# Chunked GLA attention: diagonal and distance-one (level s = 1) scores computed as elementwise products summed per head by a two-column matmul, with the fill schedule and semaphores adapted

A Trainium2 kernel in raw Bass, reviewed for correctness before it was run.

## The reference

~~~python
import jax, jax.numpy as jnp
from jax import lax
import numpy as np
D_MODEL = 1024
BATCH = 1
SEQ = 1024
DEPTH = 1
D_PLE = 256
GLA_HEADS = 4
GLA_DK = 64
GLA_DV = 128
GLA_KEY = GLA_HEADS * GLA_DK
GLA_VAL = GLA_HEADS * GLA_DV
GLA_GATE_RANK = 16
GLA_GATE_NORM = 16.0
GLA_CHUNK = 64
POOL_WINDOWS = (2, 4, 8, 16)
POOL_GROUPS = len(POOL_WINDOWS)
POOL_WIDTH = D_MODEL - GLA_VAL
POOL_GC = POOL_WIDTH // POOL_GROUPS
D_MIX = GLA_VAL + POOL_WIDTH
D_IN = 2 * GLA_KEY + 2 * GLA_VAL + GLA_GATE_RANK + POOL_WIDTH
D_FF = ((8 * D_MODEL + 3 * 256 - 1) // (3 * 256)) * 256
EPS = 1e-6
kernel_name = "hybrid_gla_multiscale_pool_block"
def rmsnorm(x, g):
    xf = x.astype(jnp.float32)
    y = xf * lax.rsqrt(jnp.mean(xf * xf, axis=-1, keepdims=True) + EPS)
    return (y * g.astype(jnp.float32)).astype(x.dtype)
def gla_chunked(q, k, v, gk):
    B, T, H, DK = q.shape
    DV = v.shape[-1]
    C = GLA_CHUNK
    N = T // C
    def to_chunks(a):
        return a.astype(jnp.float32).reshape(B, N, C, H, a.shape[-1]).transpose(1, 0, 3, 2, 4)
    qc = to_chunks(q) * (DK ** -0.5)
    kc = to_chunks(k)
    vc = to_chunks(v)
    bc = jnp.cumsum(to_chunks(gk), axis=3)
    mask = jnp.tril(jnp.ones((C, C), dtype=bool))[:, :, None]
    def step(S, inp):
        qi, ki, vi, bi = inp
        diff = bi[:, :, :, None, :] - bi[:, :, None, :, :]
        decay = jnp.exp(jnp.where(mask, diff, -jnp.inf))
        attn = jnp.einsum('bhid,bhjd,bhijd->bhij', qi, ki, decay)
        o = jnp.einsum('bhij,bhjv->bhiv', attn, vi) + \
            jnp.einsum('bhid,bhdv->bhiv', qi * jnp.exp(bi), S)
        b_last = bi[:, :, -1, :]
        S = jnp.exp(b_last)[..., None] * S + jnp.einsum(
            'bhjd,bhjv->bhdv', ki * jnp.exp(b_last[:, :, None, :] - bi), vi)
        return S, o
    S0 = jnp.zeros((B, H, DK, DV), jnp.float32)
    _, o = lax.scan(step, S0, (qc, kc, vc, bc))
    return o.transpose(1, 0, 3, 2, 4).reshape(B, T, H, DV)
def multiscale_pool(u, w_pool, pool_scale):
    B, T, _ = u.shape
    uf = u.astype(jnp.float32).reshape(B, T, POOL_GROUPS, POOL_GC)
    cs = jnp.cumsum(uf, axis=1)
    t = jnp.arange(T)
    outs = []
    for gi, w in enumerate(POOL_WINDOWS):
        c = cs[:, :, gi]
        prev = jnp.pad(c, ((0, 0), (w, 0), (0, 0)))[:, :T]
        cnt = jnp.minimum(t + 1, w).astype(jnp.float32)[None, :, None]
        outs.append((c - prev) / cnt - uf[:, :, gi])
    pooled = jnp.stack(outs, axis=2)
    y = jnp.einsum('btgc,gcd->btgd', pooled, w_pool.astype(jnp.float32))
    y = y.reshape(B, T, POOL_WIDTH) * pool_scale.astype(jnp.float32)
    return y.astype(u.dtype)
def setup_inputs(seed: int = 0) -> dict:
    key = jax.random.key(seed)
    ks = jax.random.split(key, 20)
    f32 = jnp.float32
    def nrm(k, shape, fan_in):
        return jax.random.normal(k, shape, f32) * (fan_in ** -0.5)
    def gain(k, shape):
        return 1.0 + 0.02 * jax.random.normal(k, shape, f32)
    return {
        "x": jax.random.normal(ks[0], (BATCH, SEQ, D_MODEL), f32),
        "p": jax.random.normal(ks[1], (DEPTH, BATCH, SEQ, D_PLE), f32),
        "ln_mix": gain(ks[2], (DEPTH, D_MODEL)),
        "w_in": nrm(ks[3], (DEPTH, D_MODEL, D_IN), D_MODEL),
        "w_gate_lr": nrm(ks[4], (DEPTH, GLA_GATE_RANK, GLA_KEY), GLA_GATE_RANK),
        "b_gate": 0.1 * jax.random.normal(ks[5], (DEPTH, GLA_KEY), f32),
        "gla_norm": gain(ks[6], (DEPTH, GLA_DV)),
        "w_pool": nrm(ks[7], (DEPTH, POOL_GROUPS, POOL_GC, POOL_GC), POOL_GC),
        "pool_scale": gain(ks[8], (DEPTH, POOL_WIDTH)),
        "w_out": nrm(ks[9], (DEPTH, D_MIX, D_MODEL), D_MIX),
        "ln_ffn": gain(ks[10], (DEPTH, D_MODEL)),
        "w_ffn_gate": nrm(ks[11], (DEPTH, D_MODEL, D_FF), D_MODEL),
        "w_ffn_up": nrm(ks[12], (DEPTH, D_MODEL, D_FF), D_MODEL),
        "w_ffn_down": nrm(ks[13], (DEPTH, D_FF, D_MODEL), D_FF),
        "ln_ple": gain(ks[14], (DEPTH, D_MODEL)),
        "w_ple_gate": nrm(ks[15], (DEPTH, D_MODEL, D_MODEL), D_MODEL),
        "w_ple_proj": nrm(ks[16], (DEPTH, D_PLE, D_MODEL), D_PLE),
        "ln_final": gain(ks[17], (D_MODEL,)),
    }
def reference(x, p, ln_mix, w_in, w_gate_lr, b_gate, gla_norm, w_pool, pool_scale,
              w_out, ln_ffn, w_ffn_gate, w_ffn_up, w_ffn_down, ln_ple, w_ple_gate,
              w_ple_proj, ln_final):
    B, T, _ = x.shape
    splits = np.cumsum([GLA_KEY, GLA_KEY, GLA_VAL, GLA_VAL, GLA_GATE_RANK]).tolist()
    h = x
    for i in range(DEPTH):
        a = rmsnorm(h, ln_mix[i])
        z = a @ w_in[i]
        q, k, v, g_out, g_lr, u = jnp.split(z, splits, axis=-1)
        gk = jax.nn.log_sigmoid((g_lr @ w_gate_lr[i] + b_gate[i]).astype(jnp.float32)) / GLA_GATE_NORM
        o = gla_chunked(q.reshape(B, T, GLA_HEADS, GLA_DK),
                        k.reshape(B, T, GLA_HEADS, GLA_DK),
                        v.reshape(B, T, GLA_HEADS, GLA_DV),
                        gk.reshape(B, T, GLA_HEADS, GLA_DK))
        o = rmsnorm(o, gla_norm[i]).reshape(B, T, GLA_VAL).astype(h.dtype)
        o = o * jax.nn.silu(g_out)
        y_pool = multiscale_pool(u, w_pool[i], pool_scale[i])
        mix = jnp.concatenate([o, y_pool], axis=-1) @ w_out[i]
        h = h + mix
        f = rmsnorm(h, ln_ffn[i])
        h = h + (jax.nn.silu(f @ w_ffn_gate[i]) * (f @ w_ffn_up[i])) @ w_ffn_down[i]
        e = rmsnorm(h, ln_ple[i])
        h = h + jax.nn.sigmoid(e @ w_ple_gate[i]) * (p[i].astype(h.dtype) @ w_ple_proj[i])
    return rmsnorm(h, ln_final)
_drawn_inputs = setup_inputs
def setup_inputs(seed=0):
    import zlib
    import numpy as np
    out = dict(_drawn_inputs(seed))
    spreads = {}
    factors = {'ln_mix': 3.132,
     'b_gate': 3.434,
     'gla_norm': 66.372,
     'pool_scale': 59.291,
     'ln_ffn': 13.971,
     'ln_ple': 200.0,
     'ln_final': 23.755,
     'w_ple_gate': 24.136,
     'p': 8.0,
     'w_ple_proj': 8.0}
    for name, (base, spread) in spreads.items():
        noise = np.random.default_rng([zlib.crc32(name.encode()), seed]).standard_normal(out[name].shape)
        drawn = base * np.exp(spread * noise) if base else spread * noise
        out[name] = __import__('jax').numpy.asarray(drawn.astype(out[name].dtype))
    for name, factor in factors.items():
        out[name] = (out[name] * factor).astype(out[name].dtype)
    return out
~~~

## The kernel before

This version passed the check below.

Parts that the change does not touch are left out, as marked.

~~~python
from contextlib import ExitStack
import concourse.bass as bass
from concourse import mybir
F32 = mybir.dt.float32
F32R = mybir.dt.float32r
U32 = mybir.dt.uint32
ALU = mybir.AluOpType
ACT = mybir.ActivationFunctionType
P = 128
T = 1024
D = 1024
KT = D // P
TC = 512
NC = T // TC
C = 128
NCH = T // C
HEADS, DK, DV = 4, 64, 128
KEY, VAL = HEADS * DK, HEADS * DV
KP = KEY // P
RANK = 16
PLE = 256
FF = 2816
BW = 256
BT = BW // P
WINDOWS = (2, 4, 8, 16)
NG = len(WINDOWS)
EPS = 1e-6
LEVELS = (64, 32, 16, 8, 4, 2, 1)
GROUPS = FF // BW
KB = 1024
OFF_V, OFF_G, OFF_LR = 2 * KEY, 2 * KEY + VAL, 2 * KEY + 2 * VAL
OFF_U = OFF_LR + RANK
Z_Q, Z_K, Z_V, Z_U, Z_G = 0, 2, 4, 8, 12
BLOCKS_IN = [(OFF_LR, 1), (KEY, 2), (0, 2), (OFF_U, 2), (OFF_U + BW, 2), (OFF_V, 2), (OFF_V + BW, 2), (OFF_G, 2),
             (OFF_G + BW, 2)]
NB = len(BLOCKS_IN)
BLOCK_AT = [sum(KT * P * tiles for _, tiles in BLOCKS_IN[:b]) for b in range(NB + 1)]
Z_OF = {2: Z_Q, 3: Z_U, 4: Z_U + 2, 7: Z_G, 8: Z_G + 2}
FILLS_AFTER = {(1, 3): [("gate", n) for n in range(4)], (2, 3): [("dec", n) for n in range(4)]}
for _j in range(4):
    FILLS_AFTER[3, _j] = [("diag", 2 * _j), ("diag", 2 * _j + 1)]
for _lev in range(len(LEVELS)):
    for _half in range(2):
        _at = (3 + (_lev + 1) // 2, 2 * ((_lev + 1) % 2) + _half)
        FILLS_AFTER[_at] = FILLS_AFTER.get(_at, []) + [(_lev, 2 * _half), (_lev, 2 * _half + 1)]
for _j in range(4):
    FILLS_AFTER[7, _j] = ([("kt", 2 * _j), ("kt", 2 * _j + 1)] if _j < 2 else [("kv", 2 * _j - 4), ("kv", 2 * _j - 3)]
                          ) + [("y", 2 * _j), ("y", 2 * _j + 1)]
FILLS_AFTER[8, 0] = [("o", n) for n in range(4)]
FILLS_AFTER[8, 1] = [("o", n) for n in range(4, 8)]
FILLS_AFTER[8, 2] = [("ot", n) for n in range(4)]
FILLS_AFTER[9, 0] = [("ot", n) for n in range(4, 8)]
NORM_FILLS = 2 * NC
FILL = {}
for _key in sorted(FILLS_AFTER):
    for _fill in FILLS_AFTER[_key]:
        FILL[_fill] = NORM_FILLS + len(FILL)
F_MIX_END = NORM_FILLS + len(FILL)
def const_rows():
    import numpy as np
    ident = np.eye(P, dtype=np.float32)
    tri = np.triu(np.ones((P, P), np.float32)) / 16.0
    masks = []
    for s in LEVELS:
        m = np.zeros((P, P // (2 * s), s), np.float32)
        for j in range(P):
            if j % (2 * s) < s:
                m[j, j // (2 * s), :] = 1.0
        masks.append(m.reshape(P, P // 2))
    inv = np.tile(1.0 / np.arange(1, 17, dtype=np.float32), (P, 1))
    return np.ascontiguousarray(np.concatenate([ident, tri] + masks + [inv], axis=1))
def hybrid_block(nc, x_t, p_t, gains_in, w_in, w_gate_lr, b_gate, w_pool, w_out, w_ffn_gate, w_ffn_up,
                 w_ffn_down, w_ple_gate, w_ple_proj, consts, out):
    ctx = ExitStack()
    with ctx:
# ... lines 76 to 108 left out
        state = at("state", [P, NCH, KP, DV], H0)
        k_tok = at("k_tok", [P, NCH, KEY], H0 + 8 * KB)
        o_tok = at("o_tok", [P, 2, NCH, KP, DV], H0 + 16 * KB)
        slot_at = [W0, W0 + 24 * KB, A0]
        w_raw = [at(f"w_raw{s}", [P, KT * BW], o) for s, o in enumerate(slot_at)]
        w_hi = [at(f"w_hi{s}", [P, KT * BW], o + 8 * KB, F32R) for s, o in enumerate(slot_at)]
        w_lo = [at(f"w_lo{s}", [P, KT * BW], o + 16 * KB, F32R) for s, o in enumerate(slot_at)]
        small = [S0]
        def sm(name, shape, dt=F32):
            t = at(name, shape, small[0], dt)
            n = 4
# ... lines 120 to 122 left out
            return t
        rms_all = sm("rms_all", [P, T])
        sums = sm("sums", [P, T])
        ident = sm("ident", [P, P])
        ones = sm("ones", [P, P])
        gains_all = sm("gains_all", [P, 4 * KT + NG + 1])
        gains = gains_all[:, 0:4 * KT].rearrange("p (n k) -> p n k", k=KT)
        g_pool, g_gla = gains_all[:, 4 * KT:4 * KT + NG], gains_all[:, 4 * KT + NG:4 * KT + NG + 1]
        stat = sm("stat", [P, 4, KT])
        o_sq = at("o_sq", [P, 2, TC], S0 + 4 * KB)
        squares = at("squares", [P, 2, TC], small[0])
        w_pl = sm("w_pl", [P, NG, P])
        masks = sm("masks", [P, len(LEVELS), P // 2])
        inv_t = sm("inv_t", [P, 16])
        head_t = sm("head_t", [P, 16])
        last = sm("last", [P, KP, NCH])
        o_stat = sm("o_stat", [P, 3, NCH * HEADS])
        assert small[0] <= nc.sbuf_usable_end, small[0]
        pb = [ctx.enter_context(nc.psum_tensor(f"pb{i}", [P, TC], F32)) for i in range(8)]
        def sem(name):
            return ctx.enter_context(nc.semaphore(name))
        class Ring:
            def __init__(self, name, first):
                self.filled, self.drained, self.first = sem(name + "_filled"), sem(name + "_drained"), first
            def bank(self, n):
                return pb[self.first + n % 4]
            def claim(self, n):
                if not isinstance(n, int) or n >= 4:
                    nc.tensor.wait_ge(self.drained, n - 3)
        def u_in(b):
            return 6 + 4 * (b - 2)
        U_OUT = u_in(NB)
        U_FFN = U_OUT + 16
        U_PLE = U_FFN + 8 * GROUPS
        F_NORM1, F_NORM2 = 0, F_MIX_END
        F_DOWN = F_NORM2 + NORM_FILLS
        F_NORM3 = F_DOWN + 16 * GROUPS
        F_NORM4 = F_NORM3 + NORM_FILLS
        proj, aux = Ring("proj", 0), Ring("aux", 4)
        w_landed = [sem(f"w_landed{s}") for s in range(3)]
        w_hi_ready = [sem(f"w_hi_ready{s}") for s in range(3)]
        w_lo_ready = [sem(f"w_lo_ready{s}") for s in range(3)]
        x_landed = [sem(f"x_landed{n}") for n in range(16)]
        small_landed, ident_landed, gate_w_landed, mixer_landed, p_landed = (
            sem("small_landed"), sem("ident_landed"), sem("gate_w_landed"), sem("mixer_landed"), sem("p_landed"))
        x_back, out_stored = [sem(f"x_back{k}") for k in range(KT)], sem("out_stored")
        ones_ready, lr_ones = sem("ones_ready"), sem("lr_ones")
        first_hi, first_lo = sem("first_hi"), sem("first_lo")
        x_hi_done, x_lo_done, x_sq, x_sum = sem("x_hi_done"), sem("x_lo_done"), sem("x_sq"), sem("x_sum")
        root_ready, recip_ready, diag_ready = sem("root_ready"), sem("recip_ready"), sem("diag_ready")
        soft_ready, log_ready, last_ready = sem("soft_ready"), sem("log_ready"), sem("last_ready")
        diff_ready, exp_ready, scaled_ready, exp_b_ready, q_ready = (
            sem("diff_ready"), sem("exp_ready"), sem("scaled_ready"), sem("exp_b_ready"), sem("q_ready"))
        kv_step, silu_ready = sem("kv_step"), sem("silu_ready")
        window_step, window_ready, pooled_ready = sem("window_step"), sem("window_ready"), sem("pooled_ready")
        y_hi, y_lo = sem("y_hi"), sem("y_lo")
        o_squared, o_var, o_root, o_recip, o_scaled, o_hi, o_lo = (
            sem("o_squared"), sem("o_var"), sem("o_root"), sem("o_recip"), sem("o_scaled"), sem("o_hi"), sem("o_lo"))
        f_hi_done, f_lo_done, f_sq, f_sum = sem("f_hi_done"), sem("f_lo_done"), sem("f_sq"), sem("f_sum")
        gate_silu, gu_ready, gu_hi_ready, gu_lo_ready = (
            sem("gate_silu"), sem("gu_ready"), sem("gu_hi_ready"), sem("gu_lo_ready"))
        e_hi_done, e_lo_done, e_sq, e_sum = sem("e_hi_done"), sem("e_lo_done"), sem("e_sq"), sem("e_sum")
        p_hi_done, p_lo_done, ple_sig, h_final, y_sq, y_sum, h_gained, y_first, y_second = (
            sem("p_hi_done"), sem("p_lo_done"), sem("ple_sig"), sem("h_final"), sem("y_sq"), sem("y_sum"), sem("h_gained"),
            sem("y_first"), sem("y_second"))
        block = ctx.enter_context(nc.Block())
        def in_tile(b, j):
            return (j % 2, j // 2) if b == NB - 1 else (j // 2, j % 2)
        def out_tile(n):
            return (n % 2, n // 2) if n < 4 else (n // NC, n % NC)
        OUT_AT = {out_tile(n): n for n in range(16)}
        def pair_order(n, half):
            return 4 * (n // 2) + 2 * half + n % 2
        def ple_tile(n):
            return (n // NC, n % NC) if n < 12 else (6 + n % 2, (n - 12) // 2)
        def both(c):
            return slice(c * TC, (c + 1) * TC)
        def slot_of(b):
            return b % 2, b // 2
        S_GATE, S_UP, S_DOWN = 1, 0, 2
        FFN_USE = {S_UP: 7, S_GATE: 6, S_DOWN: 0}
# ... lines 204 to 208 left out
        def _(sp):
# ... lines 210 to 221 left out
            for n in range(16):
# ... lines 223 to 226 left out
                if n == 7:
                    block_load(1)
                    sp.dma_start(ident[:], consts[:, 0:P]).then_inc(ident_landed, 16)
            block_load(2)
            sp.dma_start(tri[:], consts[:, P:2 * P]).then_inc(gate_w_landed, 16)
# ... lines 232 to 241 left out
            def residual(k):
                sp.dma_start(h[:, k, :], x_t[k]).then_inc(x_back[k], 16)
            sp.wait_ge(aux.filled, FILL["o", 7] + 1)
            for k in range(KT // 2):
                residual(k)
# ... lines 247 to 271 left out
                    sp.dma_start(out[k][:, both(c)], h[:, k, both(c)]).then_inc(out_stored, 16)
            sp.wait_ge(out_stored, 16 * NC * KT)
        @block.gpsimd
        def _(pool):
            def lo_half(s, n, size):
                pool.wait_ge(w_hi_ready[s], n + 1)
                nc.gpsimd.tensor_tensor(w_lo[s][:, 0:size], w_raw[s][:, 0:size], w_hi[s][:, 0:size].bitcast(F32),
                                        ALU.subtract).then_inc(w_lo_ready[s], 1)
            nc.gpsimd.memset(ones[:], 1.0).then_inc(ones_ready, 1)
            nc.gpsimd.memset(lr[:], 1.0).then_inc(lr_ones, 1)
            steps = [0]
            def joined():
                pool.wait_ge(window_step, steps[0])
            def windowed(g):
                pool.wait_ge(proj.drained, u_in(3) + 2 * (g + 1))
                if g:
                    pool.wait_ge(pooled_ready, 2 * g)
                src = z[:, Z_U + g, :]
                for d in range(g + 1):
                    sh, dst = 1 << d, window[:, d % 2, :]
                    if d:
                        joined()
                    nc.gpsimd.tensor_tensor(dst[:, sh:T], src[:, sh:T], src[:, 0:T - sh], ALU.add).then_inc(window_step, 1)
                    nc.gpsimd.tensor_copy(dst[:, 0:sh], src[:, 0:sh]).then_inc(window_step, 1)
                    steps[0] += 2
                    src = dst
                joined()
                w = WINDOWS[g]
                nc.gpsimd.tensor_tensor(head_t[:, 0:w], src[:, 0:w], inv_t[:, 0:w], ALU.mult).then_inc(window_ready, 1)
            def block_lo(b):
                s, n = slot_of(b)
                lo_half(s, n, KT * (P * BLOCKS_IN[b][1] if b < NB else BW))
            block_lo(0)
            half = KT * BW // 2
# ... lines 306 to 329 left out
            for n in range(16):
                total, sq = sums[:, both(n // KT)], squares[:, n % 2, :]
                pool.wait_ge(e_sq, n + 1)
                if n % KT == 0:
                    nc.gpsimd.tensor_copy(total, sq).then_inc(e_sum, 1)
                else:
                    pool.wait_ge(e_sum, n)
                    nc.gpsimd.tensor_tensor(total, total, sq, ALU.add).then_inc(e_sum, 1)
            for b in range(4):
                lo_half(2, GROUPS + b, 2 * BW)
# ... lines 340 to 347 left out
        def _(act):
# ... lines 349 to 389 left out
            block_hi(2)
            act.wait_ge(aux.drained, FILL["gate", 3] + 1)
            nc.scalar.activation(soft[:], pre[:], ACT.Abs).then_inc(soft_ready, 1)
            act.wait_ge(soft_ready, 1)
# ... lines 394 to 396 left out
            block_hi(3)
            def exp_diff(lev):
                act.wait_ge(diff_ready, 2 * (lev + 1) if lev < len(LEVELS) else 2 * len(LEVELS) + 1)
                nc.scalar.activation(scaled[:, lev % 2, :], scaled[:, lev % 2, :], ACT.Exp).then_inc(exp_ready, 1)
            exp_diff(0)
            act.wait_ge(aux.drained, FILL["dec", 3] + 1)
            nc.scalar.activation(last[:], decay[:].rearrange("p a (t c) -> p a t c", c=C)[:, :, :, C - 1], ACT.Exp
                                 ).then_inc(last_ready, 1)
            exp_diff(1)
            for b in range(4, 7):
                block_hi(b)
                exp_diff(2 * b - 6)
                exp_diff(2 * b - 5)
            block_hi(7)
            act.wait_ge(aux.filled, FILL[len(LEVELS) - 1, 3] + 1)
            nc.scalar.activation(scaled[:, 0, :], decay[:].rearrange("p a t -> p (a t)"), ACT.Exp).then_inc(exp_b_ready, 1)
            def silu_unit(b, j):
                act.wait_ge(proj.drained, u_in(b) + j + 1)
                m, c = in_tile(b, j)
                g = z[:, Z_OF[b] + m, both(c)]
                nc.scalar.activation(g, g, ACT.Silu).then_inc(silu_ready, 1)
            def square_o(f):
                act.wait_ge(aux.drained, FILL["o", f] + 1)
                if f >= 2:
                    act.wait_ge(o_squared, f - 1)
# ... lines 422 to 434 left out
            def mix_hi_y(c):
                act.wait_ge(aux.drained, FILL["y", 7] + 1)
                act.wait_ge(proj.filled, u_in(8) + 2 * c + 2)
                nc.scalar.copy(mix_hi[:, HEADS:KT, both(c)], z[:, Z_U:Z_U + NG, both(c)]).then_inc(y_hi, 1)
            def mix_hi_o(c):
                for hd in range(HEADS):
                    act.wait_ge(aux.drained, FILL["ot", 4 * c + hd] + 1)
                    nc.scalar.copy(mix_hi[:, hd, both(c)], gated[:, hd, both(c)]).then_inc(o_hi, 1)
            silu_unit(8, 0)
# ... lines 444 to 526 left out
        def _(dve):
            V = nc.vector
# ... lines 529 to 532 left out
            def norm_diag(norm, c):
# ... lines 534 to 537 left out
                V.tensor_tensor(sums[:, both(c)].rearrange("p (t c) -> p t c", c=P),
                                ident[:].unsqueeze(1).broadcast_to([P, 4, P]),
                                r.unsqueeze(2).broadcast_to([P, 4, P]), ALU.mult).then_inc(diag_ready, 1)
            def norm_take(f0, c):
                f = f0 + 2 * c + 1
# ... lines 543 to 607 left out
            lr_unit(3, 1)
            tile_unit(4, Z_K, 1)
            tile_unit(5, Z_K + 1, 1)
            flat_b = decay[:].rearrange("p a t -> p (a t)")
            flat_k = z[:, Z_K:Z_K + KP, :].rearrange("p a t -> p (a t)")
            flat_q = z[:, Z_Q:Z_Q + KP, :].rearrange("p a t -> p (a t)")
            def halves(ap, s):
                v = ap.rearrange("p (n s) -> p n s", s=2 * s)
                return v[:, :, 0:s], v[:, :, s:2 * s]
            def level_diff(lev):
                s = LEVELS[lev]
                left, right = halves(flat_b, s)
                ref = flat_b.rearrange("p (n s) -> p n s", s=2 * s)[:, :, s - 1:s].broadcast_to([P, KP * T // (2 * s), s])
                o_left, o_right = halves(scaled[:, lev % 2, :], s)
                V.tensor_tensor(o_left, ref, left, ALU.subtract).then_inc(diff_ready, 1)
                V.tensor_tensor(o_right, right, ref, ALU.subtract).then_inc(diff_ready, 1)
            def level_scale(lev):
                s = LEVELS[lev]
                dve.wait_ge(exp_ready, lev + 1)
                o_left, o_right = halves(scaled[:, lev % 2, :], s)
                V.tensor_tensor(o_left, o_left, halves(flat_k, s)[0], ALU.mult).then_inc(scaled_ready, 1)
                V.scalar_tensor_tensor(out=o_right, in0=halves(flat_q, s)[1], scalar=DK ** -0.5, in1=o_right,
                                       op0=ALU.mult, op1=ALU.mult).then_inc(scaled_ready, 1)
            def k_diff():
                b4 = decay[:].rearrange("p a (t c) -> p (a t) c", c=C)
                V.tensor_tensor(scaled[:, 1, :].rearrange("p (n c) -> p n c", c=C),
                                b4[:, :, C - 1:C].broadcast_to([P, KP * NCH, C]), b4, ALU.subtract
                                ).then_inc(diff_ready, 1)
            def k_scale():
                dve.wait_ge(exp_ready, len(LEVELS) + 1)
                V.tensor_tensor(flat_k, flat_k, scaled[:, 1, :], ALU.mult).then_inc(scaled_ready, 1)
            kv_steps = [0]
            def drain(kind, n):
                f = FILL[kind, n]
                dve.wait_ge(aux.filled, f + 1)
                bank = aux.bank(f)[:]
                if kind == "gate":
                    i = V.tensor_copy(pre[:, 2 * n:2 * n + 2, :], bank.rearrange("p (t n) -> p t n", t=2))
                elif kind == "dec":
                    if n == 0:
                        dve.wait_ge(aux.filled, f + 4)
                    i = V.tensor_copy(decay[:, n // 2, both(n % 2)], bank)
                elif kind == "diag":
                    r, t2 = n % 2, n // 2
                    i = V.scalar_tensor_tensor(
                        out=attn[:, r, 2 * t2:2 * t2 + 2, :, :].rearrange("p t a c -> p (t a) c"),
                        in0=bank.rearrange("p (a c) -> p a c", c=C), scalar=DK ** -0.5,
                        in1=ident[:].unsqueeze(1).broadcast_to([P, 2 * KP, C]), op0=ALU.mult, op1=ALU.mult)
                elif kind == "kt":
                    i = V.tensor_copy(k_tok[:, 2 * n:2 * n + 2, :], bank.rearrange("p (t c) -> p t c", t=2))
                elif kind == "y":
                    g, c = n // NC, n % NC
                    i = V.tensor_scalar(z[:, Z_U + g, both(c)], bank, g_pool[:, g:g + 1], None, ALU.mult)
                elif kind == "kv":
                    for t in range(2 * n, min(2 * n + 2, NCH - 1)):
                        part = bank[:, (t % 2) * 2 * DV:(t % 2 + 1) * 2 * DV].rearrange("p (a v) -> p a v", a=KP)
                        closing = t == min(2 * n + 1, NCH - 2)
                        if t == 0:
                            V.tensor_copy(state[:, 1, :, :], part).then_inc(kv_step, 1)
# ... lines 667 to 669 left out
                        if t == 2 * n:
                            dve.wait_ge(aux.drained, f)
                        for a in range(KP):
                            i = V.scalar_tensor_tensor(
                                out=state[:, t + 1, a, :], in0=state[:, t, a, :], scalar=last[:, a, t:t + 1],
                                in1=part[:, a, :], op0=ALU.mult, op1=ALU.add)
                            if not (closing and a == KP - 1):
                                i.then_inc(kv_step, 1)
                                kv_steps[0] += 1
                elif kind == "o":
                    i = V.tensor_copy(o_tok[:, n % 2, 2 * (n // 2):2 * (n // 2) + 2, :, :].rearrange("p t a c -> p (t a) c"),
                                      bank.rearrange("p (q c) -> p q c", c=DV))
                elif kind == "ot":
                    c, hd = n // HEADS, n % HEADS
                    i = V.scalar_tensor_tensor(out=gated[:, hd, both(c)], in0=bank, scalar=g_gla,
                                               in1=z[:, Z_G + hd, both(c)], op0=ALU.mult, op1=ALU.mult)
                else:
                    s, r, c = LEVELS[kind], n % 2, n // 2
                    dst = attn[:, r, 4 * c:4 * c + 4, :, :].rearrange("p t a (n s) -> p (t a) n s", s=2 * s)[:, :, :, s:2 * s]
                    m = masks[:, kind, :].rearrange("p (n s) -> p n s", s=s).unsqueeze(1).broadcast_to(
                        [P, 4 * KP, C // (2 * s), s])
                    before = FILL["diag", 4 * c + r + 2] if kind == 0 else FILL[kind - 1, n]
                    dve.wait_ge(aux.drained, before + 1)
                    i = V.copy_predicated(dst, m.bitcast(U32), bank.rearrange("p (a n s) -> p a n s", a=4 * KP, s=s))
                i.then_inc(aux.drained, 1)
            def drains_after(b, j):
                for kind, n in FILLS_AFTER.get((b, j), []):
                    drain(kind, n)
            def pooled(g):
                w = WINDOWS[g]
                dve.wait_ge(window_ready, g + 1)
                V.scalar_tensor_tensor(out=z[:, Z_U + g, w:T], in0=window[:, g % 2, w:T], scalar=1.0 / w,
                                       in1=z[:, Z_U + g, w:T], op0=ALU.mult, op1=ALU.subtract).then_inc(pooled_ready, 1)
                V.tensor_tensor(z[:, Z_U + g, 0:w], head_t[:, 0:w], z[:, Z_U + g, 0:w], ALU.subtract
                                ).then_inc(pooled_ready, 1)
            def o_var_of(c):
                dve.wait_ge(o_squared, 4 * c + 4)
                V.tensor_scalar(o_stat[:, 1, 16 * c:16 * c + 16], o_stat[:, 0, 16 * c:16 * c + 16], 1.0 / DV, EPS,
                                ALU.mult, ALU.add).then_inc(o_var, 1)
            def o_scale(c):
                dve.wait_ge(o_root, c + 1)
                V.reciprocal(o_stat[:, 1, 16 * c:16 * c + 16], o_stat[:, 2, 16 * c:16 * c + 16]).then_inc(o_recip, 1)
                dve.wait_ge(o_recip, c + 1)
                for f in range(4 * c, 4 * c + 4):
                    ov = o_tok[:, f % 2, 2 * (f // 2):2 * (f // 2) + 2, :, :].rearrange("p t a c -> p (t a) c")
                    V.tensor_tensor(ov, ov, o_stat[:, 1, 4 * f:4 * f + 4].unsqueeze(2).broadcast_to([P, 4, DV]),
                                    ALU.mult).then_inc(o_scaled, 1)
            def o_low(n):
                c, hd = n // HEADS, n % HEADS
# ... lines 719 to 723 left out
            for j in range(4):
                tile_unit(u_in(2) + j, Z_Q + j // 2, j % 2)
                if j == 1:
                    dve.wait_ge(soft_ready, 3)
                    V.scalar_tensor_tensor(out=soft[:], in0=pre[:], scalar=0.0, in1=soft[:], op0=ALU.min,
                                           op1=ALU.subtract).then_inc(log_ready, 1)
            drains_after(2, 3)
            dve.wait_ge(aux.drained, FILL["dec", 3] + 1)
            dve.wait_ge(proj.drained, u_in(3))
            dve.wait_ge(x_lo_done, 16)
            level_diff(0)
            for b in range(3, NB):
                for j in range(4):
                    lev = 2 * (b - 3) + j // 2
                    if j % 2 == 0 and b < 7 and lev:
                        level_diff(lev) if lev < len(LEVELS) else k_diff()
                    if b == 8 and j == 0:
                        dve.wait_ge(last_ready, 1)
                    if b in (5, 6):
                        v_unit(b, j)
                    else:
                        m, c = in_tile(b, j)
                        tile_unit(u_in(b) + j, Z_OF[b] + m, c)
                    if b == 8 and j in (1, 2):
                        o_var_of(j - 1)
                    if (b, j) == (8, 2):
                        dve.wait_ge(silu_ready, 6)
                    drains_after(b, j)
                    if (b, j) == (8, 1):
                        o_scale(0)
                    if (b, j) == (8, 2):
                        for n in range(4):
                            o_low(n)
                        o_scale(1)
                    if j % 2 == 0 and b < 7:
                        level_scale(lev) if lev < len(LEVELS) else k_scale()
                    if (b, j) in ((5, 1), (5, 3), (6, 1), (6, 3)):
                        pooled(((5, 1), (5, 3), (6, 1), (6, 3)).index((b, j)))
                    if (b, j) == (7, 0):
                        dve.wait_ge(exp_b_ready, 1)
                        V.scalar_tensor_tensor(out=flat_q, in0=flat_q, scalar=DK ** -0.5, in1=scaled[:, 0, :],
                                               op0=ALU.mult, op1=ALU.mult).then_inc(q_ready, 1)
                        dve.wait_ge(q_ready, 1)
            dve.wait_ge(silu_ready, 8)
            drains_after(9, 0)
            for n in range(4, 8):
# ... lines 770 to 859 left out
            for m in range(KT):
                V.tensor_tensor(h[:, m, both(1)], h[:, m, both(1)], aux.bank(F_NORM4 + 3)[:], ALU.mult).then_inc(y_second, 1)
        @block.tensor
        def _(pe):
            M = nc.tensor.matmul
# ... lines 865 to 878 left out
            def v_unit(n, s, j):
                wh, wl = (w[s][:].rearrange("p (k n) -> p k n", k=KT) for w in (w_hi, w_lo))
                for t in (2 * j, 2 * j + 1):
                    bank, rows = proj.bank(n)[:, (t % 2) * BW:(t % 2 + 1) * BW], slice(t * C, (t + 1) * C)
                    for k in range(KT):
                        i = split3(bank, a_hi[:, k, rows], a_lo[:, k, rows], wh[:, k, :], wl[:, k, :], k == 0, k == KT - 1)
                i.then_inc(proj.filled, 1)
            def token_sums(f0, c, ready):
                pe.wait_ge(*ready)
                aux.claim(f0 + 2 * c)
                for t in range(4):
                    i = M(aux.bank(f0 + 2 * c)[:, t:t + 1], sums[:, (4 * c + t) * P:(4 * c + t + 1) * P], ones[:, 0:1],
                          start=True, stop=True)
                i.then_inc(aux.filled, 1)
            def spread_rms(f0, norm, c):
                pe.wait_ge(diag_ready, 2 * norm + c + 1)
                aux.claim(f0 + 2 * c + 1)
                M(aux.bank(f0 + 2 * c + 1)[:], ones[:], sums[:, both(c)], start=True, stop=True).then_inc(aux.filled, 1)
            def fill(kind, n):
                f = FILL[kind, n]
                r, c = n % 2, n // 2
                rows = slice(r * DK, (r + 1) * DK)
                if kind == "o" and n == 0:
                    pe.wait_ge(kv_step, 9)
                    pe.wait_ge(aux.drained, f)
                elif kind == "o" or kind in range(len(LEVELS)) and n:
                    pass
                elif kind == "gate" and n == 0:
                    pe.wait_ge(proj.drained, 4)
                    pe.wait_ge(gate_w_landed, 16 * 3)
                elif kind == "dec" and n == 0:
                    pe.wait_ge(log_ready, 1)
                elif kind == "diag" and n == 0:
                    pe.wait_ge(proj.drained, u_in(3))
                elif kind == "kt" and n == 0:
                    pe.wait_ge(scaled_ready, 2 * len(LEVELS) + 1)
                elif kind == "kv" and n == 0:
                    pe.wait_ge(aux.drained, FILL["kt", 3] + 1)
                elif kind == "y":
                    pe.wait_ge(pooled_ready, 2 * (n // NC) + 2)
                    pe.wait_ge(mixer_landed, 16 * 3)
                elif kind == "ot":
                    pe.wait_ge(o_scaled, 4 if n < 4 else 8)
                elif n == 0:
                    pe.wait_ge(scaled_ready, 2 * (kind + 1))
                aux.claim(f)
                bank = aux.bank(f)
                if kind == "gate":
                    for j in range(2):
                        t = 2 * n + j
                        i = M(bank[:, j * KEY:(j + 1) * KEY], lr[:, t * C:(t + 1) * C], w_gl[:], start=True, stop=True)
                elif kind == "dec":
                    for j in range(4):
                        i = M(bank[:, j * C:(j + 1) * C], soft[:, 4 * (n % 2) + j, (n // 2) * P:(n // 2 + 1) * P], tri[:],
                              start=True, stop=True)
                elif kind == "diag":
                    for j in range(4):
                        t, a = 2 * c + j // 2, j % 2
                        i = M(bank[:, j * C:(j + 1) * C], z[rows, Z_K + a, t * C:(t + 1) * C],
                              z[rows, Z_Q + a, t * C:(t + 1) * C], start=True, stop=True)
                elif kind == "kt":
                    for j in range(4):
                        t, a = 2 * n + j // 2, j % 2
                        i = nc.tensor.transpose(bank[:, j * P:(j + 1) * P], z[:, Z_K + a, t * C:(t + 1) * C], ident[:])
                elif kind == "kv":
                    for t in range(2 * n, min(2 * n + 2, NCH - 1)):
                        for a in range(KP):
                            for half in range(2):
                                col = ((t % 2) * KP + a) * DV
                                i = M(bank[half * DK:(half + 1) * DK, col:col + DV],
                                      k_tok[:, t, a * P + half * DK:a * P + (half + 1) * DK],
                                      v_tok[:, t, (2 * a + half) * DV:(2 * a + half + 1) * DV], start=True, stop=True)
                elif kind == "y":
                    g, c = n // NC, n % NC
                    i = M(bank[:], w_pl[:, g, :], z[:, Z_U + g, both(c)], start=True, stop=True)
                elif kind == "o":
                    for q in range(4):
                        t, a = 2 * c + q // 2, q % 2
                        o = bank[:, q * DV:(q + 1) * DV]
                        if t:
                            M(o, z[rows, Z_Q + a, t * C:(t + 1) * C], state[rows, t, a, :], start=True, stop=False)
                        i = M(o, attn[:, r, t, a, :], v_tok[:, t, (2 * a + r) * DV:(2 * a + r + 1) * DV],
                              start=t == 0, stop=True)
                elif kind == "ot":
                    c, hd = n // HEADS, n % HEADS
                    for j in range(4):
                        i = nc.tensor.transpose(bank[:, j * P:(j + 1) * P], o_tok[:, hd % 2, 4 * c + j, hd // 2, :], ident[:])
                else:
                    s = LEVELS[kind]
                    sc = scaled[:, kind % 2, :].rearrange("p (a t c) -> p a t c", a=KP, c=C)
                    for j in range(4 * KP):
                        t, a = 4 * c + j // KP, j % KP
                        right = sc[rows, a, t, :].rearrange("p (n s) -> p n s", s=2 * s)[:, :, s:2 * s]
                        i = M(bank[:, j * C // 2:(j + 1) * C // 2], sc[rows, a, t, :], right, start=True, stop=True)
                i.then_inc(aux.filled, 1)
            def fills_after(b, j):
                for kind, n in FILLS_AFTER.get((b, j), []):
                    fill(kind, n)
            pe.wait_ge(w_lo_ready[0], 1)
            pe.wait_ge(ones_ready, 1)
            for c in range(NC):
                proj.claim(3 * c)
                unit(3 * c, 0, 1, 0, a_hi, a_lo, c, ready=lambda k: pe.wait_ge(x_lo_done, KT * c + k + 1))
                if c == 0:
                    pe.wait_ge(first_lo, 1)
                    pe.wait_ge(w_lo_ready[1], 1)
                else:
                    token_sums(F_NORM1, c, (x_sum, 16))
                for m in range(2):
# ... lines 988 to 994 left out
            for b in range(2, NB):
                s, n = slot_of(b)
                pe.wait_ge(w_lo_ready[s], n + 1)
                for j in range(4):
                    u = u_in(b) + j
                    proj.claim(u)
                    if b in (5, 6):
# ... lines 1002 to 1006 left out
            def mix_ready(c):
                return lambda k: pe.wait_ge(o_lo, HEADS * c + k + 1) if k < HEADS else pe.wait_ge(y_lo, c + 1)
            for b in range(4):
                s, n = slot_of(NB + b)
# ... lines 1011 to 1020 left out
            def ffn_group(i, first=False):
                for pair in range(2):
                    for half, s in enumerate((S_GATE, S_UP)):
                        if pair == 0:
                            pe.wait_ge(w_lo_ready[s], i + (FFN_USE[s] + 1))
                        for c in range(NC):
# ... lines 1027 to 1029 left out
                            unit(u, s, BT, pair, f_hi, f_lo, c,
                                 ready=(lambda k: pe.wait_ge(f_lo_done, OUT_AT[k, c] + 1)) if opening else None)
                            if opening and c == 0:
                                token_sums(F_NORM2, 0, (f_sum, 15))
# ... lines 1034 to 1052 left out
            for pair in range(8):
# ... lines 1054 to 1056 left out
                for n in ns:
# ... lines 1058 to 1060 left out
                    unit(u, s, BT, m % 2, e_hi, e_lo, c,
                         ready=(lambda k: pe.wait_ge(e_lo_done, KT * n + k + 1)) if n < 2 else None)
                    if n == 0:
                        token_sums(F_NORM3, 0, (e_sum, 8))
# ... lines 1065 to 1083 left out
_INS = ['x_t', 'p_t', 'gains_in', 'w_in', 'w_gate_lr', 'b_gate', 'w_pool', 'w_out', 'w_ffn_gate', 'w_ffn_up', 'w_ffn_down',
        'w_ple_gate', 'w_ple_proj', 'consts']
_OUTS = [((KT, P, T), 'float32')]
# ... lines 1087 to 1108 left out
def kernel(**inputs):
# ... lines 1110 to 1116 left out
    for name in _INS:
        a = _np.ascontiguousarray(given[name])
        arrays[f"in_{name}_dram"] = a
        args.append(nc.dram_tensor(f"in_{name}_dram", a.shape, _mybir.dt.from_np(a.dtype), kind="ExternalInput").ap())
    for i, (shape, dtype) in enumerate(_OUTS):
        dt = _mybir.dt.from_np(_np.dtype(dtype))
        args.append(nc.dram_tensor(f"out_{i}_dram", shape, dt, kind="ExternalOutput").ap())
# ... lines 1124 to 1128 left out
~~~

## The change

The diagonal and the finest level of the intra-chunk attention need only one key per query, so full score blocks for them waste TensorE and PSUM. The change multiplies q by k elementwise on VectorE and sums each head's 64 rows with a `[P, 2]` matrix of ones and zeros, `head_ones`. All 16 (chunk, pair) results for both heads then fit in 32 columns of one bank. Two vector operations per bank spread the values into `attn`: through `ident` for the diagonal and through the last mask for the neighbour entries. Eight `diag` fills and four level-6 fills become one `diag` and one `near`.

~~~diff
--- before.py
+++ after.py
@@ -25,8 +25,9 @@
 WINDOWS = (2, 4, 8, 16)
 NG = len(WINDOWS)
 EPS = 1e-6
 LEVELS = (64, 32, 16, 8, 4, 2, 1)
+NEAR = len(LEVELS) - 1
 GROUPS = FF // BW
 KB = 1024
 OFF_V, OFF_G, OFF_LR = 2 * KEY, 2 * KEY + VAL, 2 * KEY + 2 * VAL
 OFF_U = OFF_LR + RANK
@@ -36,14 +37,14 @@
 NB = len(BLOCKS_IN)
 BLOCK_AT = [sum(KT * P * tiles for _, tiles in BLOCKS_IN[:b]) for b in range(NB + 1)]
 Z_OF = {2: Z_Q, 3: Z_U, 4: Z_U + 2, 7: Z_G, 8: Z_G + 2}
 FILLS_AFTER = {(1, 3): [("gate", n) for n in range(4)], (2, 3): [("dec", n) for n in range(4)]}
-for _j in range(4):
-    FILLS_AFTER[3, _j] = [("diag", 2 * _j), ("diag", 2 * _j + 1)]
-for _lev in range(len(LEVELS)):
+FILLS_AFTER[3, 0] = [("diag", 0)]
+for _lev in range(NEAR):
     for _half in range(2):
         _at = (3 + (_lev + 1) // 2, 2 * ((_lev + 1) % 2) + _half)
         FILLS_AFTER[_at] = FILLS_AFTER.get(_at, []) + [(_lev, 2 * _half), (_lev, 2 * _half + 1)]
+FILLS_AFTER[6, 2] = [("near", 0)]
 for _j in range(4):
     FILLS_AFTER[7, _j] = ([("kt", 2 * _j), ("kt", 2 * _j + 1)] if _j < 2 else [("kv", 2 * _j - 4), ("kv", 2 * _j - 3)]
                           ) + [("y", 2 * _j), ("y", 2 * _j + 1)]
 FILLS_AFTER[8, 0] = [("o", n) for n in range(4)]
@@ -128,8 +129,9 @@
         gains_all = sm("gains_all", [P, 4 * KT + NG + 1])
         gains = gains_all[:, 0:4 * KT].rearrange("p (n k) -> p n k", k=KT)
         g_pool, g_gla = gains_all[:, 4 * KT:4 * KT + NG], gains_all[:, 4 * KT + NG:4 * KT + NG + 1]
         stat = sm("stat", [P, 4, KT])
+        head_ones = sm("head_ones", [P, 2])
         o_sq = at("o_sq", [P, 2, TC], S0 + 4 * KB)
         squares = at("squares", [P, 2, TC], small[0])
         w_pl = sm("w_pl", [P, NG, P])
         masks = sm("masks", [P, len(LEVELS), P // 2])
@@ -172,8 +174,10 @@
         root_ready, recip_ready, diag_ready = sem("root_ready"), sem("recip_ready"), sem("diag_ready")
         soft_ready, log_ready, last_ready = sem("soft_ready"), sem("log_ready"), sem("last_ready")
         diff_ready, exp_ready, scaled_ready, exp_b_ready, q_ready = (
             sem("diff_ready"), sem("exp_ready"), sem("scaled_ready"), sem("exp_b_ready"), sem("q_ready"))
+        qk_ready, diag_part, near_ready, near_part = (
+            sem("qk_ready"), sem("diag_part"), sem("near_ready"), sem("near_part"))
         kv_step, silu_ready = sem("kv_step"), sem("silu_ready")
         window_step, window_ready, pooled_ready = sem("window_step"), sem("window_ready"), sem("pooled_ready")
         y_hi, y_lo = sem("y_hi"), sem("y_lo")
         o_squared, o_var, o_root, o_recip, o_scaled, o_hi, o_lo = (
@@ -277,8 +281,11 @@
                 pool.wait_ge(w_hi_ready[s], n + 1)
                 nc.gpsimd.tensor_tensor(w_lo[s][:, 0:size], w_raw[s][:, 0:size], w_hi[s][:, 0:size].bitcast(F32),
                                         ALU.subtract).then_inc(w_lo_ready[s], 1)
             nc.gpsimd.memset(ones[:], 1.0).then_inc(ones_ready, 1)
+            for r in range(2):
+                for col in range(2):
+                    nc.gpsimd.memset(head_ones[r * DK:(r + 1) * DK, col:col + 1], float(r == col)).then_inc(ones_ready, 1)
             nc.gpsimd.memset(lr[:], 1.0).then_inc(lr_ones, 1)
             steps = [0]
             def joined():
                 pool.wait_ge(window_step, steps[0])
@@ -407,9 +414,9 @@
                 block_hi(b)
                 exp_diff(2 * b - 6)
                 exp_diff(2 * b - 5)
             block_hi(7)
-            act.wait_ge(aux.filled, FILL[len(LEVELS) - 1, 3] + 1)
+            act.wait_ge(aux.filled, FILL["near", 0] + 1)
             nc.scalar.activation(scaled[:, 0, :], decay[:].rearrange("p a t -> p (a t)"), ACT.Exp).then_inc(exp_b_ready, 1)
             def silu_unit(b, j):
                 act.wait_ge(proj.drained, u_in(b) + j + 1)
                 m, c = in_tile(b, j)
@@ -627,8 +634,15 @@
                 o_left, o_right = halves(scaled[:, lev % 2, :], s)
                 V.tensor_tensor(o_left, o_left, halves(flat_k, s)[0], ALU.mult).then_inc(scaled_ready, 1)
                 V.scalar_tensor_tensor(out=o_right, in0=halves(flat_q, s)[1], scalar=DK ** -0.5, in1=o_right,
                                        op0=ALU.mult, op1=ALU.mult).then_inc(scaled_ready, 1)
+            def qk_product():
+                V.scalar_tensor_tensor(out=scaled[:, 1, :], in0=flat_q, scalar=DK ** -0.5, in1=flat_k, op0=ALU.mult,
+                                       op1=ALU.mult).then_inc(qk_ready, 1)
+            def near_product():
+                dve.wait_ge(scaled_ready, 2 * (NEAR + 1))
+                left, right = halves(scaled[:, NEAR % 2, :], LEVELS[NEAR])
+                V.tensor_tensor(left, left, right, ALU.mult).then_inc(near_ready, 1)
             def k_diff():
                 b4 = decay[:].rearrange("p a (t c) -> p (a t) c", c=C)
                 V.tensor_tensor(scaled[:, 1, :].rearrange("p (n c) -> p n c", c=C),
                                 b4[:, :, C - 1:C].broadcast_to([P, KP * NCH, C]), b4, ALU.subtract
@@ -647,13 +661,27 @@
                     if n == 0:
                         dve.wait_ge(aux.filled, f + 4)
                     i = V.tensor_copy(decay[:, n // 2, both(n % 2)], bank)
                 elif kind == "diag":
-                    r, t2 = n % 2, n // 2
-                    i = V.scalar_tensor_tensor(
-                        out=attn[:, r, 2 * t2:2 * t2 + 2, :, :].rearrange("p t a c -> p (t a) c"),
-                        in0=bank.rearrange("p (a c) -> p a c", c=C), scalar=DK ** -0.5,
-                        in1=ident[:].unsqueeze(1).broadcast_to([P, 2 * KP, C]), op0=ALU.mult, op1=ALU.mult)
+                    for r in range(2):
+                        i = V.tensor_tensor(
+                            attn[:, r].rearrange("p t a c -> p (t a) c"),
+                            ident[:].unsqueeze(1).broadcast_to([P, NCH * KP, C]),
+                            bank[:, 0:2 * NCH * KP].rearrange("p (n r) -> p n r", r=2)[:, :, r:r + 1].broadcast_to(
+                                [P, NCH * KP, C]), ALU.mult)
+                        if r == 0:
+                            i.then_inc(diag_part, 1)
+                elif kind == "near":
+                    dve.wait_ge(aux.drained, f)
+                    for r in range(2):
+                        i = V.copy_predicated(
+                            attn[:, r].rearrange("p t a (n s) -> p (t a) n s", s=2)[:, :, :, 1:2],
+                            masks[:, NEAR, :].rearrange("p (n s) -> p n s", s=1).unsqueeze(1).broadcast_to(
+                                [P, NCH * KP, C // 2, 1]).bitcast(U32),
+                            bank[:, 0:2 * NCH * KP].rearrange("p (n r s) -> p n r s", r=2, s=1)[:, :, r:r + 1, :].broadcast_to(
+                                [P, NCH * KP, C // 2, 1]))
+                        if r == 0:
+                            i.then_inc(near_part, 1)
                 elif kind == "kt":
                     i = V.tensor_copy(k_tok[:, 2 * n:2 * n + 2, :], bank.rearrange("p (t c) -> p t c", t=2))
                 elif kind == "y":
                     g, c = n // NC, n % NC
@@ -687,9 +715,11 @@
                     s, r, c = LEVELS[kind], n % 2, n // 2
                     dst = attn[:, r, 4 * c:4 * c + 4, :, :].rearrange("p t a (n s) -> p (t a) n s", s=2 * s)[:, :, :, s:2 * s]
                     m = masks[:, kind, :].rearrange("p (n s) -> p n s", s=s).unsqueeze(1).broadcast_to(
                         [P, 4 * KP, C // (2 * s), s])
-                    before = FILL["diag", 4 * c + r + 2] if kind == 0 else FILL[kind - 1, n]
+                    before = FILL["diag", 0] if kind == 0 else FILL[kind - 1, n]
+                    if kind == 0:
+                        dve.wait_ge(diag_part, 1)
                     dve.wait_ge(aux.drained, before + 1)
                     i = V.copy_predicated(dst, m.bitcast(U32), bank.rearrange("p (a n s) -> p a n s", a=4 * KP, s=s))
                 i.then_inc(aux.drained, 1)
             def drains_after(b, j):
@@ -731,8 +761,9 @@
             dve.wait_ge(aux.drained, FILL["dec", 3] + 1)
             dve.wait_ge(proj.drained, u_in(3))
             dve.wait_ge(x_lo_done, 16)
             level_diff(0)
+            qk_product()
             for b in range(3, NB):
                 for j in range(4):
                     lev = 2 * (b - 3) + j // 2
                     if j % 2 == 0 and b < 7 and lev:
@@ -756,8 +787,10 @@
                             o_low(n)
                         o_scale(1)
                     if j % 2 == 0 and b < 7:
                         level_scale(lev) if lev < len(LEVELS) else k_scale()
+                        if lev == NEAR:
+                            near_product()
                     if (b, j) in ((5, 1), (5, 3), (6, 1), (6, 3)):
                         pooled(((5, 1), (5, 3), (6, 1), (6, 3)).index((b, j)))
                     if (b, j) == (7, 0):
                         dve.wait_ge(exp_b_ready, 1)
@@ -900,17 +933,19 @@
                 rows = slice(r * DK, (r + 1) * DK)
                 if kind == "o" and n == 0:
                     pe.wait_ge(kv_step, 9)
                     pe.wait_ge(aux.drained, f)
-                elif kind == "o" or kind in range(len(LEVELS)) and n:
+                elif kind == "o" or kind in range(NEAR) and n:
                     pass
                 elif kind == "gate" and n == 0:
                     pe.wait_ge(proj.drained, 4)
                     pe.wait_ge(gate_w_landed, 16 * 3)
                 elif kind == "dec" and n == 0:
                     pe.wait_ge(log_ready, 1)
-                elif kind == "diag" and n == 0:
-                    pe.wait_ge(proj.drained, u_in(3))
+                elif kind == "diag":
+                    pe.wait_ge(qk_ready, 1)
+                elif kind == "near":
+                    pe.wait_ge(near_ready, 1)
                 elif kind == "kt" and n == 0:
                     pe.wait_ge(scaled_ready, 2 * len(LEVELS) + 1)
                 elif kind == "kv" and n == 0:
                     pe.wait_ge(aux.drained, FILL["kt", 3] + 1)
@@ -930,13 +965,12 @@
                 elif kind == "dec":
                     for j in range(4):
                         i = M(bank[:, j * C:(j + 1) * C], soft[:, 4 * (n % 2) + j, (n // 2) * P:(n // 2 + 1) * P], tri[:],
                               start=True, stop=True)
-                elif kind == "diag":
-                    for j in range(4):
-                        t, a = 2 * c + j // 2, j % 2
-                        i = M(bank[:, j * C:(j + 1) * C], z[rows, Z_K + a, t * C:(t + 1) * C],
-                              z[rows, Z_Q + a, t * C:(t + 1) * C], start=True, stop=True)
+                elif kind in ("diag", "near"):
+                    sc = scaled[:, 1 if kind == "diag" else NEAR % 2, :].rearrange("p (a t c) -> p t a c", a=KP, c=C)
+                    for j in range(NCH * KP):
+                        i = M(bank[:, 2 * j:2 * j + 2], sc[:, j // KP, j % KP, :], head_ones[:], start=True, stop=True)
                 elif kind == "kt":
                     for j in range(4):
                         t, a = 2 * n + j // 2, j % 2
                         i = nc.tensor.transpose(bank[:, j * P:(j + 1) * P], z[:, Z_K + a, t * C:(t + 1) * C], ident[:])
@@ -974,9 +1008,9 @@
             def fills_after(b, j):
                 for kind, n in FILLS_AFTER.get((b, j), []):
                     fill(kind, n)
             pe.wait_ge(w_lo_ready[0], 1)
-            pe.wait_ge(ones_ready, 1)
+            pe.wait_ge(ones_ready, 5)
             for c in range(NC):
                 proj.claim(3 * c)
                 unit(3 * c, 0, 1, 0, a_hi, a_lo, c, ready=lambda k: pe.wait_ge(x_lo_done, KT * c + k + 1))
                 if c == 0:
~~~

## The check

The check is the build for the chip, then a run in the instruction-level simulator with its race detector on. The run must end, and the outputs must be finite and agree with the reference within bounds. The ways it can end:

A. it passes
B. a data race: two accesses to the same memory (SBUF, PSUM or DRAM) that nothing orders, a PSUM bank conflict among them
C. a semaphore race: a wait that different increments can meet, or an increment or clear that is not ordered with a wait and can change what the wait sees
D. deadlock or hang: instructions wait on each other for ever, whether the build finds the cycle, the simulator stops, or the run times out
E. NaN or inf turns up in an output or on the way
F. wrong values: finite, but they differ from the reference by more than the check allows
G. a read of memory that was never written or still holds another tile's data, or an access out of bounds
H. the build refuses the kernel: no space, an operand or instruction that the hardware rules do not allow, or a check of the builder such as low-precision accumulation
I. the chip stops the program with an error

## The review, before the run

**Ordering of the two-part `near` drain (highest risk).** The drain issues two `copy_predicated` operations.
- The r = 0 one writes `attn[:, 0]` and increments only `near_part`.
- The r = 1 one writes `attn[:, 1]` and increments `aux.drained`.
- The reader is the `o` fill on TensorE, which for even n loads `attn[:, 0, t, a, :]`. It waits on `pe.wait_ge(kv_step, 9)` and `pe.wait_ge(aux.drained, f)`.
- No line waits on `near_part`, on any engine.

The r = 0 write therefore reaches its reader only if a later VectorE completion counts as proof of an earlier one. The rest of the kernel does not always rely on that:
- The sibling `diag` drain gets `dve.wait_ge(diag_part, 1)` before level 0.
- `kv_step` is awaited to its full 9 on TensorE beside `aux.drained`.
- `dve.wait_ge(q_ready, 1)` directly follows its producer, though VectorE does not visibly reread `flat_q`.

Later VectorE waits on `aux.drained` (in the `kv` drains) count the increment of r = 1 and none of r = 0. If only semaphore edges order completions, r = 0 races with `o` fills 0, 2, 4 and 6. The Trainium skill's page "VectorE: DVE Perf Modes" says back-to-back vector operations need a semaphore for visibility.

**Fill numbers.**
- gate is 4–7, dec 8–11, diag 12, levels 0–5 are 13–36, near 37, kt/y/kv 38–53, o 54–61, ot 62–69.
- `F_MIX_END` is 70 instead of 80, so later fills shift two banks in the ring. `Ring.bank` and `claim` take the absolute number, so this is safe unless omitted code assumes a phase.
- Each fill below `F_MIX_END` still increments `aux.drained` exactly once.

**`scaled[:, 1]`.**
- `qk_product` writes it after the `proj.drained` wait for all q and k tiles.
- TensorE waits `qk_ready`.
- `level_diff(1)` at (3, 2) follows the diag drain's `aux.filled` wait at (3, 0), which also orders it after `qk_product`. Safe.

**`scaled[:, 0]` for `near`.**
- `near_product` waits `scaled_ready` ≥ 14, which is seven levels times two.
- TensorE waits `near_ready`.
- ACT overwrites only after `aux.filled` reaches `FILL["near", 0] + 1`. Safe.

**Other counts.**
- `diff_ready` still reaches 15 for `k_diff`.
- kt still waits `scaled_ready` 15.
- `ones_ready` receives five increments and TensorE waits 5.

**Level 0 over the diagonal.** It waits `diag_part` 1 and `aux.drained` 13, so both halves are covered. `near` waits `aux.drained` 37, so all level-5 writes are finished.

**Deadlock.** `qk_product` precedes block 3. `near_product` is at (6, 0), its fill and drain at (6, 2). Fill 37 needs 34 drains, and level 5 drains at (6, 0) and (6, 1). No cycle found.

**Layouts.**
- Column 2j + r with j = 2t + a matches the drain's `(n r)` view and `attn`'s `(t a)` order.
- Only the 32 written columns are read.
- Each bank's matmuls are closed groups with `start=True, stop=True`.
- Each vector operation has one PSUM input.

**Values.**
- At s = 1 the left factor is k times exp(0) and the right factor is scaled q times the decay. The product sits at even token j.
- The mask selects row j = 2n and column 2n + 1. Odd rows hold finite unused sums.
- `DK ** -0.5` is applied once in each path.

**`head_ones`.** It is allocated before `squares`, so nothing visible overlaps it. All four quarters are written. It costs 8 bytes before any rounding, so the space assertion is a small risk.

**Early `attn` writes.** All of `attn` is now written at (3, 0). Its address is omitted, so an alias cannot be fully excluded.

Least trusted: the r = 0 half of the `near` drain, whose semaphore is raised and never awaited.

A 0.30, B 0.57, C 0.02, D 0.02, E 0.01, F 0.03, G 0.01, H 0.03, I 0.01.
Forecast: B.

## The result

The version failed with a data race.

~~~text
RaceCondition: Serialization hazard (Pool instruction with Q7 core 4 writing SBUF partitions 64-79 then Pool instruction with Q7 core 0 writing SBUF partitions 64-79): the earlier instruction is Pool instruction #5 and engine Pool is only synchronized with Pool instructions through #4 when the current instruction issues; two Q7 cores both reading, or both writing, the same 16 SBUF partitions at the same time can corrupt data and hang the Pool engine (seen on trn2 hardware). Make the Pool engine wait for the earlier instruction's completion before it issues the current one.
Earlier instruction:
I-249 :  PL Memset out=[dt.float32@ones_93_set:[[128, 128], [1, 128]]] mode=Const constant=1065353216  update:S[ones_ready]++1
Current instruction:
I-252 :  PL Memset out=[dt.float32@head_ones_96_set+128:[[2, 64], [1, 1]]] mode=Const constant=0  update:S[ones_ready]++1
~~~

## The repair

A later version passed the same check. Against the failing version:

~~~diff
--- before.py
+++ after.py
@@ -278,19 +278,21 @@
         @block.gpsimd
         def _(pool):
             def lo_half(s, n, size):
                 pool.wait_ge(w_hi_ready[s], n + 1)
                 nc.gpsimd.tensor_tensor(w_lo[s][:, 0:size], w_raw[s][:, 0:size], w_hi[s][:, 0:size].bitcast(F32),
                                         ALU.subtract).then_inc(w_lo_ready[s], 1)
             nc.gpsimd.memset(ones[:], 1.0).then_inc(ones_ready, 1)
             for r in range(2):
                 for col in range(2):
+                    pool.wait_ge(ones_ready, 1 + 2 * r + col)
                     nc.gpsimd.memset(head_ones[r * DK:(r + 1) * DK, col:col + 1], float(r == col)).then_inc(ones_ready, 1)
+            pool.wait_ge(ones_ready, 5)
             nc.gpsimd.memset(lr[:], 1.0).then_inc(lr_ones, 1)
             steps = [0]
             def joined():
                 pool.wait_ge(window_step, steps[0])
             def windowed(g):
                 pool.wait_ge(proj.drained, u_in(3) + 2 * (g + 1))
                 if g:
                     pool.wait_ge(pooled_ready, 2 * g)
                 src = z[:, Z_U + g, :]
~~~

## Why

**The fault.** It lies in the Pool stream, in how `head_ones` is initialised:

- `nc.gpsimd.memset(ones[:], 1.0).then_inc(ones_ready, 1)` writes all 128 partitions.
- The new loop then issues four memsets on `head_ones[r * DK:(r + 1) * DK, col:col + 1]`, with no Pool wait between any of the five.

**The pair.** The current instruction has `head_ones_96_set+128:[[2, 64], [1, 1]]` and `constant=0`. With two elements per row, offset 128 is row 64, column 0. That is the trip r = 1, col = 0, where `float(r == col)` is 0. The numbers agree: the `ones` memset is I-249, the two r = 0 trips follow, and I-252 is the third trip. The earlier instruction, I-249, is the one the message counts as Pool #5.

**Why they clash.** The `ones` memset starts at partition 0, so core 4 writes partitions 64-79. The r = 1 memset starts at partition 64, and the message names core 0 as the writer of 64-79. The cores are thus counted from the instruction's own start partition. Core 0 may finish its share of `ones` (partitions 0-15) and both small r = 0 memsets, then start on 64-79 while core 4 is still writing there.

The Trainium skill's page "GPSIMD Engine Reference" says that a core starts the next instruction once its own share is done, whatever the others are doing. The two writes touch different tensors. The clash is two cores in the same 16 partitions, not overlapping bytes.

The r = 0 trips raise nothing against `ones`. They start at partition 0, so each core stays on the partitions it had before.

**The repair.** `pool.wait_ge(ones_ready, 1 + 2 * r + col)` waits for exactly the memsets already issued: 1, 2, 3 and 4. At r = 1, col = 0 the value 3 requires `ones` and both r = 0 memsets. Since every trip waits, no later increment can stand in for an earlier one. The waits name only earlier Pool work, so they cannot block for ever. This orders the real completions, so it cures the fault and does not merely quiet the checker.

For the reported pair the wait of 1 on the first trip already suffices. The waits of 2, 3 and 4 are stricter than the message requires. The r = 0 and r = 1 memsets cover different partitions, and the two r = 1 memsets give each core the same ones.

`pool.wait_ge(ones_ready, 5)` guards the other side: a later Pool instruction that starts at partition 0 and spans 128 partitions would put core 4 back on 64-79 after core 0 wrote there. `lo_half` in `block_lo(0)` has that form, since `[:, 0:size]` takes all `P` partitions of its tiles. Whether `lr` does cannot be seen, because its allocation is left out. Waiting only for 1 before the loop and 5 after it is the smaller repair the evidence supports (not run).

**Not the cause.** The repair touches nothing in the `diag`, `near`, `qk_ready` or `near_part` code, and the repaired version passed. The rest of the change therefore meets the check as written, including the never-awaited `near_part`.

**Not settled.** How long the overlap would last in time is not shown. Nor is it shown which of the later waits the checker would insist on.

## On a chip

The tool message says such an overlap can corrupt data and hang the Pool engine and that this was seen on trn2 hardware. The Trainium skill's "GPSIMD Engine Reference" supports that consecutive Pool instructions do not hold the cores together, though its measured case is a stale read and not two writes. No chip run of this kernel is shown, so how often these short memsets would really collide is unknown.

## The review in hindsight

The letter was right, but for the wrong place. The review put its trust lowest in "the r = 0 half of the `near` drain, whose semaphore is raised and never awaited". The repair left that drain unchanged and the check passed, so that suspicion was not the fault.

The real fault sat under a step that raised no race: "It is allocated before `squares`, so nothing visible overlaps it. All four quarters are written." A similar step was "`ones_ready` receives five increments and TensorE waits 5." The first looked at bytes, the second at the TensorE consumer. Neither asked what orders the five Pool instructions among themselves.

The code showed the sign. Every other Pool operand printed, such as `ones[:]`, `w_lo[s][:, 0:size]` and `dst[:, sh:T]`, takes the partition dimension whole. The `r * DK` slice at r = 1 starts at partition 64, three instructions after a 128-partition memset and with no wait between. `joined()` in the same block shows the kernel already waiting on Pool's own completions.

## What to carry to other kernels

When a change adds a GpSimd instruction that starts at a partition other than 0, work out which core serves which 16 partitions, counting cores from that instruction's start as the tool message did here. If any Pool instruction not yet separated from it by a wait or an explicit drain uses another core on the same partitions in the same way (both reading, or both writing), make Pool wait for the earlier completion, even when the tensors differ. Check the instructions after the new one as well as those before it, and not just the nearest: here two others stood between the pair. A semaphore that the consumer awaits in full does not order the producers among themselves.
